# A change to a kernel

A Trainium2 kernel in Tile. Each change is traced through the code before it is run; then its result is given, and at the end why.

## The inputs

From the reference program:

~~~python
D_MODEL = 1024
BATCH = 1
SEQ = 1024
DEPTH = 2
DEC_BATCH = 8
DEC_SEQ = 1
PAST_LEN = 1024
PAGE_SIZE = 128
N_EVEN = (DEPTH + 1) // 2
N_ODD = DEPTH // 2
EPS = 1e-6
CONV_K = 4
ATT_HEADS = 8
ATT_HD = 64
ATT_W = ATT_HEADS * ATT_HD
ROT_DIM = ATT_HD // 4
ROPE_THETA = 500000.0
DILATION_PATTERNS = ((128, 1), (512, 4), (2048, 16))
WIN_MAX = max(w for w, _ in DILATION_PATTERNS)
SSD_HEADDIM = 64
SSD_INNER = D_MODEL
SSD_HEADS = SSD_INNER // SSD_HEADDIM
SSD_GROUPS = 2
SSD_STATE = 128
SSD_CHUNK = 128
SSD_CONV_CH = SSD_INNER + 2 * SSD_GROUPS * SSD_STATE
EVEN_SPLITS = (ATT_W, ATT_W, ATT_W, ATT_W, SSD_INNER, SSD_CONV_CH, SSD_HEADS)
EVEN_IN = sum(EVEN_SPLITS)
EVEN_MIX = ATT_W + SSD_INNER
MLSTM_INNER = 2 * D_MODEL
MLSTM_HEADS = 8
MLSTM_HD = MLSTM_INNER // MLSTM_HEADS
MLSTM_CHUNK = 128
ODD_SPLITS = (MLSTM_INNER, MLSTM_INNER, MLSTM_INNER, MLSTM_INNER, MLSTM_HEADS, MLSTM_HEADS, MLSTM_INNER)
ODD_IN = sum(ODD_SPLITS)
~~~

The reference program's inputs, by name, type and shape:

~~~text
x_prompt: float32 [1, 1024, 1024]
x_sample: float32 [8, 1, 1024]
cache_attn_k: float32 [1, 8, 1024, 8, 64]
cache_attn_v: float32 [1, 8, 1024, 8, 64]
state_ssd_conv: float32 [1, 8, 3, 1536]
state_ssd: float32 [1, 8, 16, 64, 128]
state_mlstm_conv: float32 [1, 8, 3, 4096]
state_mlstm_c: float32 [1, 8, 8, 256, 256]
state_mlstm_n: float32 [1, 8, 8, 256]
state_mlstm_m: float32 [1, 8, 8]
norm_w: float32 [2, 1024]
final_norm_w: float32 [1024]
w_in_even: float32 [1, 1024, 4624]
w_out_even: float32 [1, 1536, 1024]
ssd_conv_w: float32 [1, 4, 1536]
ssd_conv_b: float32 [1, 1536]
ssd_dt_bias: float32 [1, 16]
ssd_a_log: float32 [1, 16]
ssd_d: float32 [1, 16]
ssd_norm_w: float32 [1, 1024]
w_in_odd: float32 [1, 1024, 10256]
w_out_odd: float32 [1, 2048, 1024]
mlstm_conv_w: float32 [1, 4, 4096]
mlstm_conv_b: float32 [1, 4096]
mlstm_igate_b: float32 [1, 8]
mlstm_fgate_b: float32 [1, 8]
mlstm_norm_w: float32 [1, 2048]
~~~

## The kernel

This version passes the check below. Parts that the changes do not touch are left out, as marked.

~~~python
from collections import deque
from contextlib import ExitStack
import concourse.bass as bass
from concourse import mybir
F32 = mybir.dt.float32
F32R = mybir.dt.float32r
AF = mybir.ActivationFunctionType
ALU = mybir.AluOpType
AX = mybir.AxisListType
PSUM = bass.MemoryType.PSUM
DRAM = bass.MemoryType.DRAM
T = 1032
NP = 1024
NS = 8
CH = 344
W1 = 388
VC = 258
KB = 3
SLABS0 = 15
SLABS1 = 15
PS_MM = 3
EPS = 1e-6
PIECES = ((0, 128), (128, 128), (256, 256), (512, 520))
LOG1P = [1.0, 1.0 / 3, 1.0 / 5, 1.0 / 7, 1.0 / 9, 1.0 / 11, 1.0 / 13, 1.0 / 15]
def body(ctx, tc, I, O):
    nc = tc.nc
    V, A, G, PE = nc.vector, nc.scalar, nc.gpsimd, nc.tensor
    mult, add, sub, mx, mn = ALU.mult, ALU.add, ALU.subtract, ALU.max, ALU.min
    load = nc.sync.dma_start
    store = nc.sync.dma_start
    def pool(name, bufs=1, stack=ctx, **kw):
        return stack.enter_context(tc.tile_pool(name=name, bufs=bufs, **kw))
    gcst = pool("gcst")
    smg = pool("smg", 2)
    xpool = pool("xpool", 16)
    rawp = pool("rawp", 3)
    tmpp = pool("tmpp", 4)
    ps = pool("ps", 4, space=PSUM)
    dr = pool("dr", 1, space=DRAM)
    cur = {}
    def scope(tag, slabs):
        st = ctx.enter_context(ExitStack())
        cur["stack"] = st
        cur["cst"] = pool("cst" + tag, 1, st)
        cur["sm"] = pool("sm" + tag, 2, st)
        cur["slab"] = pool("slab" + tag, slabs, st)
        return st
    def S(name, dt=F32):
        return cur["slab"].tile([128, 1040], dt, tag="S", name=name)
    def XS(name, dt=F32R):
        return xpool.tile([128, 1040], dt, tag="X", name=name)
    def EP(name, dt=F32):
        return cur["ep"].tile([128, 1040], dt, tag="E", name=name)
    def SM(name, shape, bufs=2, dt=F32):
        return cur["sm"].tile(shape, dt, tag=name, name=name, bufs=bufs)
    def R(name, shape, bufs=2):
        return SM(name, shape, bufs, F32R)
    def MM(name="mm"):
        return ps.tile([128, 512], F32, tag="mm", name=name, bufs=PS_MM)
    def X(name="ax"):
        return ps.tile([128, 512], F32, tag="ax", name=name, bufs=8 - PS_MM)
    def TMP(name="tmp"):
        return tmpp.tile([128, 520], F32, tag="tmp", name=name)
    def D(name, shape):
        return dr.tile(shape, F32, name=name)
    def C(name, shape, src=None, p=None):
        t = (p or cur["cst"]).tile(shape, F32, name=name)
        if src is not None:
            load(t, src)
        return t
    def split(hi, lo, src, eng=V):
        A.copy(hi, src)
        eng.tensor_tensor(lo, src, hi.bitcast(F32), sub)
    def wsplit(src, n, th, tl, eng=V):
        raw = rawp.tile([128, 1040], F32, tag="raw", name="raw")
        load(raw[:, :n], src)
        split(th[:, :n], tl[:, :n], raw[:, :n], eng)
        return th, tl
    def mm3(out, terms):
        n = 3 * len(terms)
        i = 0
        for ah, al, bh, bl in terms:
            for l, r in ((ah, bh), (ah, bl), (al, bh)):
                PE.matmul(out, l, r, start=i == 0, stop=i == n - 1)
                i += 1
    class Weights:
        def __init__(self, srcs, engs=(V,), first=()):
            self.engs = deque(engs)
            self.first = deque(first)
            self.srcs = deque(srcs)
            self.ready = deque()
        def fetch(self):
            if self.srcs:
                src, n = self.srcs.popleft()
                p = cur["w"]
                th = p.tile([128, 1024], F32R, tag="wh", name="wh")
                tl = p.tile([128, 1024], F32R, tag="wl", name="wl")
                eng = self.first.popleft() if self.first else self.engs[0]
                self.ready.append(wsplit(src, n, th, tl, eng))
                self.engs.rotate(-1)
        def next(self, ahead=1):
            while len(self.ready) <= ahead and self.srcs:
                self.fetch()
            return self.ready.popleft()
    def proj_c(w, xh, xl, c):
        p = MM("pf")
        cs = slice(c * CH, (c + 1) * CH)
        terms = []
        for k in range(8):
            ws = slice(k * 128, (k + 1) * 128)
            terms.append((w[0][:, ws], w[1][:, ws], xh[k][:, cs], xl[k][:, cs]))
        mm3(p[:, :CH], terms)
        return p
    layer0 = scope("0", SLABS0)
    xs0 = []
    def x_load(c0, n):
        kk = 1024 // min(n, 512)
        tiles = [S(f"x{c0}").rearrange("p (j t) -> p j t", j=kk)[:, :, :n] if n == 520 else S(f"x{c0}")[:, : kk * n].rearrange("p (j t) -> p j t", j=kk) for _ in range(8 // kk)]
        for j, t in enumerate(tiles):
            load(t, I["xT"][:, j * kk : j * kk + kk, c0 : c0 + n])
        xs0.append(lambda k: tiles[k // kk][:, k % kk])
    x_load(*PIECES[0])
    ident = C("ident", [128, 128], I["ident"], gcst)
    normw = C("normw", [128, 2, 8], I["normw"], gcst)
    ones = C("ones", [128, 128], None, gcst)
    G.memset(ones, 1.0)
    mhalf = C("mhalf", [128, 16], None, gcst)
    G.memset(mhalf, -0.5)
    def blocks(n):
        w = 65 if n == 260 else 128
        return w, [(o, min(w, n - o)) for o in range(0, n, w)]
    def stat_r(accs, n, scale, post):
        p = X("pst")
        r = smg.tile([128, 8], F32, tag="str", name="str")
        w, bl = blocks(n)
        for j, (o, m) in enumerate(bl):
            for i, acc in enumerate(accs):
                PE.matmul(p[:m, j : j + 1], acc[:, o : o + m], ones[:, 0:1], start=i == 0, stop=i == len(accs) - 1)
        nb = n // w
        for m, js in ((w, slice(0, nb)), (n % w, slice(nb, nb + 1))):
            if m:
                rs = r[:m, js]
                V.tensor_scalar(rs, p[:m, js], scale, EPS, mult, add)
                G.tensor_tensor(rs, rs, mhalf[:m, js], ALU.pow)
                if post != 1.0:
                    V.tensor_scalar(rs, rs, post, None, mult)
        return r
    def r_bcast(r, n):
        out = []
        for j, (o, m) in enumerate(blocks(n)[1]):
            if o % 512 == 0:
                p = X("prb")
                out.append((o, min(512, n - o), p))
            dg = smg.tile([128, 128], F32, tag="dg", name="dg")
            V.tensor_scalar(dg[:m, :m], ident[:m, :m], r[:m, j : j + 1], None, mult)
            PE.matmul(p[:, o % 512 : o % 512 + m], ones[:m, :], dg[:m, :m], start=True, stop=True)
        return out
    def hsum(acc, src, first, dve=False):
        q = acc if first else TMP("sq")[:, : src.shape[-1]]
        if dve:
            V.tensor_tensor(q, src, src, mult)
        else:
            A.activation(q, src, AF.Square)
        if not first:
            V.tensor_tensor(acc, acc, q, add)
    def scaled(t, src, wcol, pbs):
        for o, w, p in pbs:
            V.scalar_tensor_tensor(t[:, o : o + w], src[:, o : o + w], wcol, p[:, :w], mult, mult)
    def sink(src, wcol, pbs, hi, lo, eng=V, xs=None):
        scaled(src, src, wcol, pbs)
        split(hi, lo, src, eng)
        if xs is not None:
            split(xs[:, 0:8], xs[:, 8:16], src[:, 512:520])
    def pairs(tiles):
        return lambda k, c0, w: tiles[k // 2][:, (k % 2) * 520 + c0 : (k % 2) * 520 + c0 + w]
    def gate_c(w, xh, xl, c, dst):
        p = proj_c(w, xh, xl, c)
        th = TMP("gth")
        A.activation(th[:, :CH], p[:, :CH], AF.Tanh, scale=0.5)
        V.scalar_tensor_tensor(dst, th[:, :CH], 1.0, p[:, :CH], add, mult)
    def conv_c(w, xh, xl, c, raw, samp):
        p = proj_c(w, xh, xl, c)
        if c < 2:
            A.copy(raw[:, 3 + c * CH : 3 + (c + 1) * CH], p[:, :CH])
        else:
            A.copy(raw[:, 3 + 2 * CH : 3 + NP], p[:, : CH - 8])
            V.tensor_copy(samp, p[:, CH - 8 : CH])
    def conv_tail(raw, o, w4, b1, tail):
        V.tensor_scalar(o[:, :NP], raw[:, 0:NP], w4[:, 0:1], b1, mult, add)
        for j in range(1, 4):
            V.scalar_tensor_tensor(o[:, :NP], raw[:, j : j + NP], w4[:, j : j + 1], o[:, :NP], mult, add)
        G.tensor_scalar(tail, raw[:, NP : NP + 3], 1.0, None, mult)
        A.activation(raw[:, :NP], o[:, :NP], AF.Tanh)
        V.scalar_tensor_tensor(o[:, :NP], raw[:, :NP], 1.0, o[:, :NP], add, mult)
    def conv_raw(raw=None):
        raw = S("craw") if raw is None else raw
        G.memset(raw[:, 0:3], 0.0)
        return raw
    def conv_sample(raws, hist, w, b, n, outconv):
        y = SM("csy", [128, n, 8], 1)
        t = SM("cst", [128, n, 8], 1)
        def wb(j):
            return w[:, :, j : j + 1].broadcast_to([128, n, 8])
        V.tensor_tensor(y, hist[:, :, 0, :], wb(0), mult)
        for j in range(1, 4):
            src = hist[:, :, j, :] if j < 3 else raws
            V.tensor_tensor(t, src, wb(j), mult)
            V.tensor_tensor(y, y, t, add)
        V.tensor_tensor(y, y, b.unsqueeze(2).broadcast_to([128, n, 8]), add)
        A.activation(t, y, AF.Tanh)
        V.scalar_tensor_tensor(t, t, 1.0, y, add, mult)
        store(outconv[:, :, 0:2, :], hist[:, :, 1:3, :])
        store(outconv[:, :, 2, :], raws)
        return t
    def softplus_neg(x, n, neg):
        sp = TMP("sp")
        a, e, u = (sp[:, j * 144 : j * 144 + n] for j in range(3))
        A.activation(e, x, AF.Abs)
        A.activation(e, e, AF.Exp, scale=-1.0)
        V.tensor_scalar(a, e, 2.0, None, add)
        V.reciprocal(a, a)
        V.tensor_tensor(e, e, a, mult)
        V.tensor_tensor(u, e, e, mult)
        V.tensor_scalar(a, u, LOG1P[7], None, mult)
        for c in LOG1P[6:0:-1]:
            V.scalar_tensor_tensor(a, a, c, u, add, mult)
        V.scalar_tensor_tensor(a, a, LOG1P[0], e, add, mult)
        if neg:
            V.tensor_scalar(x, x, 0.0, None, mn)
            V.scalar_tensor_tensor(x, a, -2.0, x, mult, add)
        else:
            V.tensor_scalar(x, x, 0.0, None, mx)
            V.scalar_tensor_tensor(x, a, 2.0, x, mult, add)
    xh = [XS(f"xh{k}") for k in range(8)]
    xl = [XS(f"xl{k}") for k in range(8)]
    w1stack = ctx.enter_context(ExitStack())
    w1p = pool("w1p", 5, w1stack)
    def w1_fetch(g, j):
        th = w1p.tile([128, 2 * W1], F32R, tag="w1h", name="w1h")
        tl = w1p.tile([128, 2 * W1], F32R, tag="w1l", name="w1l")
        return wsplit(I["w1"][g, j], 2 * W1, th, tl, (V, G)[j % 2])
    w1q = deque((g, j) for g in range(4) for j in range(4))
    w1r = deque()
    bg = deque()
    def bpump(n):
        for _ in range(n):
            if bg:
                bg.popleft()()
    def xn0_piece(i, c0, n):
        cs = slice(c0, c0 + n)
        box = {}
        def square(k):
            x = xs0[i](k)
            if i == 0:
                if k < 2:
                    box.setdefault("acc", []).append(TMP("acc")[:, :n])
                hsum(box["acc"][k % 2], x, k < 2, k % 2 == 1)
                return
            if k == 0:
                box["acc"] = [TMP("acc")[:, :n]]
            hsum(box["acc"][0], x, k == 0)
        def stat():
            box["r"] = stat_r(box["acc"], n, 1.0 / 1024, 1.0)
        def bcast():
            box["p"] = r_bcast(box["r"], n)
        def out(k):
            sink(xs0[i](k), normw[:, 0, k : k + 1], box["p"], xh[k][:, cs], xl[k][:, cs], (V, G)[k % 2])
        bg.extend(lambda k=k: square(k) for k in range(8))
        bg.extend([stat, bcast])
        bg.extend(lambda k=k: out(k) for k in range(8))
    for i, (c0, n) in enumerate(PIECES):
        xn0_piece(i, c0, n)
    bpump(8)
    for _ in range(2):
        w1r.append(w1_fetch(*w1q.popleft()))
    x_load(*PIECES[1])
    for _ in range(2):
        w1r.append(w1_fetch(*w1q.popleft()))
    for p in PIECES[2:]:
        x_load(*p)
    bpump(10)
    blkT = C("blkT", [16, 128], I["blkT"], gcst)
    tri = C("tri", [128, 128], I["tri"], gcst)
    fnw = C("fnw", [128, 8], I["fnw"], gcst)
    rot_c = C("rot_c", [128, 9, 16], I["rot_c"])
    rot_s = C("rot_s", [128, 9, 16], I["rot_s"])
    amask = S("amask")
    load(amask[:, :512], I["amask"])
    dtr = C("dtr", [128, 9, 16])
    G.memset(dtr, 0.0)
    scw = C("scw", [128, 12, 4], I["scw"])
    scb = C("scb", [128, 12], I["scb"])
    G.tensor_scalar(scw, scw, 0.5, None, mult)
    G.tensor_scalar(scb, scb, 0.5, None, mult)
    dsk = C("dsk", [128, 8], I["dsk"])
    snw = C("snw", [128, 8], I["snw"])
    qd = D("qd", [8, 512])
    kd = D("kd", [8, 512])
    vd = D("vd", [8, 512])
    ad = D("ad", [4, 128, NP])
    zd = D("zd", [12, 128, T])
    qT = [None] * 4
    kT = [None] * 4
    vt = [None] * 4
    side = deque()
    def pump(n=1):
        for _ in range(n):
            if side:
                side.popleft()()
    att_state = {}
    vc = [None] * 4
    vcd = [D(f"vcd{g}", [1024, 128]) for g in range(4)]
    def att_load(g):
        vv = vt[g][:, :1024].rearrange("p (b f) -> p b f", b=8)
        store(vcd[g].rearrange("(b p) f -> p b f", p=128), vv)
        store(O["av"].rearrange("(b p) f -> p b f", p=128)[:, :, g * 128 : g * 128 + 128], vv)
        vc[g] = S("vc")
        load(vc[g][:, :1024].rearrange("p (b q) -> p b q", b=2), vcd[g].rearrange("(b p r) f -> p b (r f)", b=2, r=4))
    def att_block(b, j):
        if j < 4:
            i = 4 * b + j
            n = 128 if i == 0 else 256
            return slice(128 * i, 128 * i + 128), slice(128 * i + 128 - n, 128 * i + 128), n, amask[:, 256 - n : 256]
        r = j - 4
        n = 128 * (b + 1)
        return slice(512 * b + r, 512 * b + 512, 4), slice(r, 512 * (b + 1), 4), n, amask[:, 512 - n : 512]
    def att_a(u, g, b, j):
        if j == 0:
            u["s"] = SM("ast", [128, 2, 4, 2, 2])
            u["P"] = []
        if j % 4 == 0:
            u["P"].append([S("P"), S("P")])
        qs, ks, n, mask = att_block(b, j)
        kind, x = divmod(j, 4)
        pp = []
        for h in range(2):
            hs = slice(h * 64, h * 64 + 64)
            p = X("pS")
            PE.matmul(p[:, :n], qT[g][hs, qs], kT[g][hs, ks], start=True, stop=True)
            pp.append(p)
        for h in range(2):
            P = u["P"][kind][h][:, x * 256 : x * 256 + n]
            st = u["s"][:, kind, x, h]
            V.tensor_tensor_reduce(P, pp[h][:, :n], mask, scale=1.0, scalar=1e30, op0=add, op1=mn, accum_out=st[:, 0:1])
            A.activation(P, P, AF.Exp, bias=st[:, 0:1], scale=-1.0, accum_out=st[:, 1:2])
    def att_x(u, g, b):
        own = u["s"]
        oth = u["o"] = SM("aot", [128, 2, 4, 2, 2])
        dst = D(f"sx{g}{b}", [2, 512, 4])
        store(dst[0].rearrange("(i p) v -> p i v", p=128), own[:, 0].rearrange("p i h v -> p i (h v)"))
        store(dst[1].rearrange("(p r) v -> p r v", r=4), own[:, 1].rearrange("p i h v -> p i (h v)"))
        load(oth[:, 0].rearrange("p i h v -> p i (h v)"), dst[1].rearrange("(i p) v -> p i v", p=128))
        load(oth[:, 1].rearrange("p i h v -> p i (h v)"), dst[0].rearrange("(p r) v -> p r v", r=4))
    def att_f(u, g, b):
        own, oth = (t.rearrange("p k i h v -> p (k i h) v") for t in (u["s"], u["o"]))
        t = SM("aft", [128, 4, 16])
        V.tensor_tensor(t[:, 2], own[:, :, 0], oth[:, :, 0], mn)
        V.tensor_tensor(t[:, 0], t[:, 2], own[:, :, 0], sub)
        V.tensor_tensor(t[:, 1], t[:, 2], oth[:, :, 0], sub)
        A.activation(t[:, 0:2], t[:, 0:2], AF.Exp)
        V.tensor_tensor(t[:, 2], t[:, 0], own[:, :, 1], mult)
        V.tensor_tensor(t[:, 3], t[:, 1], oth[:, :, 1], mult)
        V.tensor_tensor(t[:, 2], t[:, 2], t[:, 3], add)
        V.reciprocal(t[:, 2], t[:, 2])
        V.tensor_tensor(t[:, 0], t[:, 0], t[:, 2], mult)
        u["f"] = t[:, 0].rearrange("p (k i h) -> p k i h", k=2, h=2)
    def att_b(u, g, b, j):
        kind, x = divmod(j, 4)
        _, _, n, _ = att_block(b, j)
        if j == 0:
            u["po"] = X("pO")
        po = u["po"]
        pt = X("pT")
        for h in range(2):
            P = u["P"][kind][h][:, x * 256 : x * 256 + n]
            V.tensor_scalar(P, P, u["f"][:, kind, x, h : h + 1], None, mult)
            for k in range(0, n, 128):
                PE.transpose(pt[:, h * n + k : h * n + k + 128], P[:, k : k + 128], ident)
        PT = TMP("PT")
        if j % 2:
            A.copy(PT[:, : 2 * n], pt[:, : 2 * n])
        else:
            V.tensor_copy(PT[:, : 2 * n], pt[:, : 2 * n])
        nk = n // 128
        for k in range(nk):
            for h in range(2):
                if kind == 0:
                    o = (4 * b + x + 1 - nk + k) * 128
                    v = vt[g][:, o + h * 64 : o + h * 64 + 64]
                    qs = slice(x * 128, x * 128 + 128)
                else:
                    o = (k * 4 + x) * 128
                    v = vc[g][:, o + h * 64 : o + h * 64 + 64]
                    qs = slice(x, 512, 4)
                PE.matmul(po[h * 64 : h * 64 + 64, qs], v, PT[:, h * n + k * 128 : h * n + k * 128 + 128], start=j + k == 0, stop=j == 7 and k == nk - 1)
        if j == 7:
            t = TMP("at")
            A.copy(t[:, :512], po)
            store(ad[g][:, 512 * b : 512 * b + 512], t[:, :512])
    attq = deque()
    units = []
    for g in range(4):
        for b in range(2):
            u = {}
            prev = units[-1] if units else None
            ag = [lambda u=u, g=g, b=b, j=j: att_a(u, g, b, j) for j in range(8)]
            ag.append(lambda u=u, g=g, b=b: att_x(u, g, b))
            bq = prev[1] if prev else []
            bq_self = [lambda u=u, g=g, b=b: att_f(u, g, b)] + [lambda u=u, g=g, b=b, j=j: att_b(u, g, b, j) for j in range(8)]
            units.append((u, bq_self))
            seq = ag[:4] + bq[:5]
            for i in range(5):
                seq += ag[4 + i : 5 + i] + bq[5 + i : 6 + i]
            attq.append((g, seq))
    attq = deque((g, f) for g, seq in attq for f in seq)
    attq.extend((3, f) for f in units[-1][1])
    def att_pump(n, limit):
        for _ in range(n):
            if attq and attq[0][0] < limit:
                attq.popleft()[1]()
    def qkv_block(g, b, wp):
        m = 128 if b < 8 else 8
        c0 = b * 128
        p = MM("pq")
        terms = []
        for k in range(8):
            wv = slice((k % 2) * W1, (k % 2) * W1 + W1)
            terms.append((xh[k][:, c0 : c0 + m], xl[k][:, c0 : c0 + m], wp[k // 2][0][:, wv], wp[k // 2][1][:, wv]))
        mm3(p[:m, :W1], terms)
        qk = SM("qk", [128, 4, 64], 3)
        A.copy(qk[:m].rearrange("p a b -> p (a b)"), p[:m, 0:256])
        V.tensor_copy(dtr[:m, b, 4 * g : 4 * g + 4], p[:m, 384:388])
        ra = SM("ra", [128, 4, 16])
        cb = rot_c[:m, b : b + 1, :].broadcast_to([m, 4, 16])
        s1 = rot_s[:m, b : b + 1, 0:8].broadcast_to([m, 4, 8])
        s2 = rot_s[:m, b : b + 1, 8:16].broadcast_to([m, 4, 8])
        G.tensor_tensor(ra[:m, :, 0:8], qk[:m, :, 8:16], s1, mult)
        G.tensor_tensor(ra[:m, :, 8:16], qk[:m, :, 0:8], s2, mult)
        G.tensor_tensor(qk[:m, :, 0:16], qk[:m, :, 0:16], cb, mult)
        G.tensor_tensor(qk[:m, :, 0:16], qk[:m, :, 0:16], ra[:m], add)
        if b < 8:
            V.tensor_copy(vt[g][:, c0 : c0 + 128], p[:, 256:384])
            store(O["ak"][c0 : c0 + 128, g * 128 : g * 128 + 128], qk[:, 2:4, :].rearrange("p a b -> p (a b)"))
            return qk
        gs = slice(g * 128, g * 128 + 128)
        vs = SM("vs", [8, 128])
        A.copy(vs, p[:8, 256:384])
        store(O["aks"][:, gs], qk[:8, 2:4, :].rearrange("p a b -> p (a b)"))
        store(O["avs"][:, gs], vs)
        store(qd[:, gs], qk[:8, 0:2, :].rearrange("p a b -> p (a b)"))
        store(kd[:, gs], qk[:8, 2:4, :].rearrange("p a b -> p (a b)"))
        store(vd[:, gs], vs)
    def qk_T(g, b, qk):
        c0 = b * 128
        pt = X("pqk")
        for j in range(2):
            PE.transpose(pt[:, j * 128 : j * 128 + 128], qk[:, 2 * j : 2 * j + 2, :].rearrange("p a b -> p (a b)"), ident)
        A.activation(qT[g][:, c0 : c0 + 128], pt[:, 0:128], AF.Copy, scale=-0.125)
        V.tensor_copy(kT[g][:, c0 : c0 + 128], pt[:, 128:256])
    for g in range(4):
        while len(w1r) < 4:
            w1r.append(w1_fetch(*w1q.popleft()))
        wp = [w1r.popleft() for _ in range(4)]
        qT[g], kT[g], vt[g] = S("qT"), S("kT"), S("vt")
        prev = None
        for b in range(9):
            qk = qkv_block(g, b, wp)
            if prev is not None:
                qk_T(g, b - 1, prev)
            prev = qk
            if b == 7 and w1q:
                w1r.append(w1_fetch(*w1q.popleft()))
            att_pump(4, g)
            if g == 0 and b < 4:
                bpump((18, 18, 9, 9)[b])
        att_load(g)
    w1stack.close()
    wstack0 = ctx.enter_context(ExitStack())
    cur["w"] = pool("wp0", 2, wstack0)
    cur["ep"] = pool("ep0", 3, wstack0)
    eap = pool("eap", 2, wstack0)
    wq0 = Weights([(I["wf"][f], 1024) for f in range(24)])
    dtb = C("dtb", [128, 16], I["dtb"].partition_broadcast(128))
    alog = C("alog", [128, 16], I["alog"].partition_broadcast(128))
    dtf = dtr.rearrange("p a b -> p (a b)")
    dta = C("dta", [128, 9, 16])
    dtaf = dta.rearrange("p a b -> p (a b)")
    acum = C("acum", [128, 128])
    nacum = C("nacum", [128, 128])
    wl = C("wl", [128, 128])
    dec = C("dec", [128, 128])
    acd = D("acd", [128, 128])
    def dt_prep():
        V.tensor_tensor(dtr, dtr, dtb.unsqueeze(1).broadcast_to([128, 9, 16]), add)
        softplus_neg(dtf, 144, False)
        A.activation(alog, alog, AF.Exp)
        V.tensor_scalar(alog, alog, -1.0, None, mult)
        V.tensor_tensor(dta, dtr, alog.unsqueeze(1).broadcast_to([128, 9, 16]), mult)
        pac = X("pac")
        PE.matmul(pac[:, 0:128], tri, dtaf[:, 0:128], start=True, stop=True)
        PE.matmul(pac[:, 128:256], ones, dtaf[:, 0:128], start=True, stop=True)
        PE.matmul(pac[:, 256:384], dtaf[:, 0:128], tri, start=True, stop=True)
        V.tensor_copy(acum, pac[:, 0:128])
        V.tensor_scalar(nacum, acum, -1.0, None, mult)
        V.tensor_tensor(wl, pac[:, 128:256], acum, sub)
        A.activation(wl, wl, AF.Exp)
        V.tensor_tensor(wl, wl, dtf[:, 0:128], mult)
        A.activation(dec, pac[:, 128:256], AF.Exp)
        act_sb = smg.tile([128, 128], F32, tag="dg", name="act_sb")
        V.tensor_copy(act_sb, pac[:, 256:384])
        store(acd, act_sb)
    decm = C("decm", [128, 129], I["decm"])
    q_b = C("q_b", [128, 64])
    k_b = C("k_b", [128, 64])
    v_b = C("v_b", [128, 64])
    dsc = C("dsc", [128, 129])
    dao = C("dao", [128, 66])
    attd = D("attd", [8, 512])
    asamp = C("asamp", [128, 4, 8])
    def dec_prep():
        for t, src in ((q_b, qd), (k_b, kd), (v_b, vd)):
            for hf in range(2):
                load(t[hf * 64 : hf * 64 + 64], src.rearrange("b (h d) -> (b h) d", d=64))
    def dec_k(j):
        t = EP("dk")
        load(t[:, :1024], I["ck"][:, j * 1024 : j * 1024 + 1024])
        tv = t[:, :1024].rearrange("p (a b) -> p a b", b=64)
        G.tensor_tensor(tv, tv, q_b.unsqueeze(1).broadcast_to([128, 16, 64]), mult)
        V.reduce_sum(dsc[:, j * 16 : j * 16 + 16], tv, AX.X)
    def dec_soft():
        t = SM("dnk", [128, 64], 1)
        V.tensor_tensor(t, q_b, k_b, mult)
        V.reduce_sum(dsc[:, 128:129], t, AX.X)
        V.scalar_tensor_tensor(dsc, dsc, 0.125, decm, mult, add)
        V.reduce_max(dao[:, 65:66], dsc, AX.X)
        nm_ = SM("dnm", [128, 1], 1)
        V.tensor_scalar(nm_, dao[:, 65:66], -1.0, None, mult)
        A.activation(dsc, dsc, AF.Exp, bias=nm_, accum_out=dao[:, 64:65])
    def dec_v(j):
        t = EP("dv")
        load(t[:, :1024], I["cv"][:, j * 1024 : j * 1024 + 1024])
        tv = t[:, :1024].rearrange("p (a b) -> p a b", b=128)
        G.tensor_tensor(tv, tv, dsc[:, 0:128].unsqueeze(1).broadcast_to([128, 8, 128]), mult)
        V.reduce_sum(dao[:, j * 8 : j * 8 + 8], tv, AX.X)
    def dec_fin():
        V.scalar_tensor_tensor(dao[:, 0:64], v_b, dsc[:, 128:129], dao[:, 0:64], mult, add)
        o2 = SM("do2", [64, 66], 1)
        load(o2, dao[64:128])
        e = SM("de", [64, 4], 1)
        V.tensor_tensor(e[:, 0:1], dao[0:64, 65:66], o2[:, 65:66], mx)
        V.tensor_tensor(e[:, 1:2], dao[0:64, 65:66], e[:, 0:1], sub)
        V.tensor_tensor(e[:, 2:3], o2[:, 65:66], e[:, 0:1], sub)
        A.activation(e[:, 1:3], e[:, 1:3], AF.Exp)
        V.tensor_scalar(o2[:, 0:65], o2[:, 0:65], e[:, 2:3], None, mult)
        V.scalar_tensor_tensor(o2[:, 0:65], dao[0:64, 0:65], e[:, 1:2], o2[:, 0:65], mult, add)
        V.reciprocal(e[:, 3:4], o2[:, 64:65])
        V.tensor_scalar(o2[:, 0:64], o2[:, 0:64], e[:, 3:4], None, mult)
        store(attd.rearrange("b (h d) -> (b h) d", d=64), o2[:, 0:64])
        o3 = TMP("do3")[:8, :512]
        load(o3, attd)
        att_state["o3"] = o3
    def dec_fin2():
        o3 = att_state["o3"]
        p = X("pda")
        for g in range(4):
            PE.transpose(p[:, g * 8 : g * 8 + 8], o3[:, g * 128 : g * 128 + 128], ident[:8, :8])
        V.tensor_copy(asamp.rearrange("p a b -> p (a b)"), p[:, 0:32])
    dq = deque([dec_prep])
    dq.extend(lambda j=j: dec_k(j) for j in range(8))
    dq.append(dec_soft)
    dq.extend(lambda j=j: dec_v(j) for j in range(8))
    dq.append(dec_fin)
    def rest():
        pass
    def dpump(n):
        for _ in range(n):
            if dq:
                dq.popleft()()
    scs = C("scs", [128, 12, 3, 8], I["scs"])
    xbs = C("xbs", [128, 12, 8])
    cvo = C("cvo", [128, 12, 3])
    xbc = []
    for f in range(12):
        w = wq0.next()
        raw = conv_raw()
        o = S("cout")
        for c in range(3):
            conv_c(w, xh, xl, c, raw, xbs[:, f])
            if f < 6:
                att_pump(2, 4)
            if f > 3:
                dpump(1)
        conv_tail(raw, o, scw[:, f], scb[:, f : f + 1], cvo[:, f])
        xbc.append(o)
        if f == 5:
            att_pump(80, 4)
        if f == 7:
            dt_prep()
    xy, bc = xbc[:8], xbc[8:]
    store(O["sconv"], cvo)
    st = C("ssdst", [128, 1040])
    ssd_state = {}
    def ssd_prep(c, g):
        tok = slice(c * 128, c * 128 + 128)
        g0 = c * 16 + g * 8
        E = EP("sE")[:, :1024]
        load(E, acd[g0 : g0 + 8, :].rearrange("h i -> (h i)").partition_broadcast(128))
        Ev = E.rearrange("p (h i) -> p h i", h=8)
        Bt, Ct = bc[g], bc[2 + g]
        ea = None
        if c > 0:
            ea = eap.tile([128, 512], F32, tag="ea", name="ea")
            for u in range(2):
                src = acd[g0 : g0 + 8, :].rearrange("(j u) i -> u j i", u=2)[u]
                load(ea[u * 64 : u * 64 + 64].rearrange("p (j i) -> p j i", j=4), src.partition_broadcast(64))
        G.affine_select(Ev, Ev, [[0, 8], [1, 128]], ALU.is_ge, -1e30, base=0, channel_multiplier=-1)
        for h in range(8):
            A.activation(Ev[:, h], Ev[:, h], AF.Exp, bias=nacum[:, g0 + h : g0 + h + 1])
        if c > 0:
            A.activation(ea, ea, AF.Exp)
        pc = X("pcb")
        PE.matmul(pc[:, 0:128], Bt[:, tok], Ct[:, tok], start=True, stop=True)
        PE.transpose(pc[:, 128:256], Bt[:, tok], ident)
        V.tensor_tensor(Ev, Ev, pc[:, 0:128].unsqueeze(1).broadcast_to([128, 8, 128]), mult)
        bt = SM("sbt", [128, 128])
        A.copy(bt, pc[:, 128:256])
        px = X("pxt")
        for j in range(4):
            PE.transpose(px[:, j * 128 : j * 128 + 128], xy[4 * g + j][:, tok], ident)
        xx = S("sx")
        gi = slice(g0, g0 + 8)
        xd = xx[:, 0:512].rearrange("p (h d) -> p h d", h=8)
        xw = xx[:, 512:1024].rearrange("p (h d) -> p h d", h=8)
        pxv = px.rearrange("p (h d) -> p h d", h=8)
        V.tensor_tensor(xd, pxv, dtf[:, gi].unsqueeze(2).broadcast_to([128, 8, 64]), mult)
        V.tensor_tensor(xw, pxv, wl[:, gi].unsqueeze(2).broadcast_to([128, 8, 64]), mult)
        ssd_state[c, g] = (Ev, ea, bt, xx, xd)
    def ssd_main(c, g):
        tok = slice(c * 128, c * 128 + 128)
        gi = slice(c * 16 + g * 8, c * 16 + g * 8 + 8)
        Ev, ea, bt, xx, xd = ssd_state.pop((c, g))
        py = X("py")
        for j in range(4):
            for hh in range(2):
                h = 2 * j + hh
                o = py[hh * 64 : hh * 64 + 64, j * 128 : j * 128 + 128]
                PE.matmul(o, xd[:, h], Ev[:, h], start=True, stop=True)
        if c > 0:
            pi = X("pi")
            for j in range(4):
                PE.matmul(pi[:, j * 128 : j * 128 + 128], st[:, g * 512 + j * 128 : g * 512 + j * 128 + 128], bc[2 + g][:, tok], start=True, stop=True)
        pl = X("psl")
        PE.matmul(pl, bt, xx[:, 512:1024], start=True, stop=True)
        sg = st[:, g * 512 : g * 512 + 512]
        if c > 0:
            V.tensor_tensor(ea, pi, ea, mult)
        if c == 0:
            V.tensor_copy(sg, pl)
        else:
            sv = sg.rearrange("p (h d) -> p h d", h=8)
            V.tensor_tensor(sv, sv, dec[:, gi].unsqueeze(2).broadcast_to([128, 8, 64]), mult)
            V.tensor_tensor(sg, sg, pl, add)
        for j in range(4):
            f = 4 * g + j
            V.scalar_tensor_tensor(xy[f][:, tok], xy[f][:, tok], dsk[:, f : f + 1], py[:, j * 128 : j * 128 + 128], mult, add)
            if c > 0:
                G.tensor_tensor(xy[f][:, tok], xy[f][:, tok], ea[:, j * 128 : j * 128 + 128], add)
    x_b = C("x_b", [128, 64])
    y_b = C("y_b", [128, 64])
    BC_b = C("BC_b", [128, 256])
    B_b, C_b = BC_b[:, 0:128], BC_b[:, 128:256]
    dsc2 = C("dsc2", [128, 4])
    sxd = D("sxd", [64, 128])
    sdd = D("sdd", [8, 32])
    syd = D("syd", [8, 1024])
    def dss_prep():
# ... lines 677 to 684 left out
        t2 = smg.tile([128, 128], F32, tag="dg", name="dst2")[:64]
# ... lines 686 to 700 left out
    def dss_step(j):
# ... lines 702 to 705 left out
        for u in range(2):
            o = TMP("dso")[:, :512]
            ov = o.rearrange("p (a b) -> p a b", b=128)
            tu = t[:, u * 512 : u * 512 + 512]
# ... lines 710 to 715 left out
    def dss_fin():
        V.scalar_tensor_tensor(y_b, x_b, dsc2[:, 2:3], y_b, mult, add)
        store(syd.rearrange("b (h d) -> (b h) d", d=64), y_b)
    def dss_load():
        o3 = rawp.tile([128, 1040], F32, tag="raw", name="so3")[:8, :1024]
        load(o3, syd)
        att_state["o3"] = o3
    def dss_fin2():
        o3 = att_state["o3"]
        p = X("psy")
        for f in range(8):
            PE.transpose(p[:, f * 8 : f * 8 + 8], o3[:, f * 128 : f * 128 + 128], ident[:8, :8])
        for f in range(8):
            V.tensor_copy(xy[f][:, NP:T], p[:, f * 8 : f * 8 + 8])
# ... lines 730 to 735 left out
    def mix_y(hv, alloc):
        n = 520 if hv else 512
        c0 = 512 * hv
        box = {}
        zs = deque()
        def zload(f):
            z = TMP("zl") if hv else eap.tile([128, 512], F32, tag="ea", name="zl")
            load(z[:, :n], zd[f, :, c0 : c0 + n])
            zs.append(z)
        def gate(f):
            y = xy[f][:, c0 : c0 + n]
            if f == 0:
                zload(0)
            if f < 7:
                zload(f + 1)
            V.tensor_tensor(y, y, zs.popleft()[:, :n], mult)
            if f == 0:
                box["acc"] = SM("yac", [128, 520], 1)[:, :n]
            hsum(box["acc"], y, f == 0)
        def stat():
            box["r"] = stat_r([box["acc"]], n, 0.25 / 1024, 0.5)
        def bcast():
            box["p"] = r_bcast(box["r"], n)
        def out(k):
            if k % 2 == 0:
                for u in range(2):
                    yop[hv][u].append(alloc(k // 2, u))
            hi, lo = (pairs(yop[hv][u])(k, 0, n) for u in range(2))
            sink(xy[k][:, c0 : c0 + n], snw[:, k : k + 1], box["p"], hi, lo)
        bg.extend(lambda f=f: gate(f) for f in range(8))
        bg.extend([rest, rest, stat, rest, bcast])
        bg.extend(lambda k=k: out(k) for k in range(8))
    def mix_att(hv, src, ps_):
        n = 520 if hv else 512
        for p in ps_:
            for u in range(2):
                aop[hv][u].append(XS("ao"))
            r, hi, lo = (t.rearrange("p (j t) -> p j t", j=2)[:, :, :n] for t in (src(p), aop[hv][0][p], aop[hv][1][p]))
            split(hi, lo, r)
    def out_f(wq, nk, ops, hv, res, dst, done=None):
        n = 520 if hv else 512
        r = TMP("res")
        load(r[:, :n], res)
        if dst is None:
            dst = r
        pieces = ((0, 264, MM("po")), (264, 256, X("po"))) if hv else ((0, 512, MM("po")),)
        def mms(i, wt, piece):
            c0, m, p = piece
            w, o = wt
            ah, al = (ops[hv][u](i, c0, m) for u in range(2))
            ws = slice(o, o + 128)
            for q, (wt, at) in enumerate(((w[0], ah), (w[0], al), (w[1], ah))):
                PE.matmul(p[:, :m], wt[:, ws], at, start=i == 0 and q == 0, stop=i == nk - 1 and q == 2)
        def evac(piece):
            c0, m, p = piece
            V.tensor_tensor(dst[:, c0 : c0 + m], p[:, :m], r[:, c0 : c0 + m], add)
# ... lines 792 to 813 left out
    def wstream(wts):
        st_ = {"n": 0}
        def get(i):
            if st_["n"] % 8 == 0:
                st_["w"] = wts.next()
            o = (st_["n"] % 8) * 128
            st_["n"] += 1
            return st_["w"], o
        return get
    sq = deque((c, g) for c in range(8) for g in range(2))
    pend = deque()
    def ssd_pump(n=1):
        for _ in range(n):
            if sq:
                k = sq.popleft()
                ssd_prep(*k)
                pend.append(k)
            if len(pend) > 1 or (pend and not sq):
                ssd_main(*pend.popleft())
# ... lines 833 to 835 left out
    for f in range(12):
# ... lines 837 to 847 left out
        for c in range(3):
            t = TMP("gz")
            c0 = c * CH
            if f >= 8:
                a = TMP("al")
                n = min(CH, NP - c0)
                load(a[:, :n], ad[f - 8, :, c0 : c0 + n])
# ... lines 855 to 872 left out
            if c > 0:
                n = max(512 - c0, 0)
                V.scalar_tensor_tensor(t[:, n:CH], t[:, n:CH], 0.5, a[:, n:CH], mult, mult)
                store(zd[f][:, c0 + n : c0 + CH], t[:, n:CH])
            bpump(2)
    bpump(40)
    mix_att(0, lambda p: gA[p], (0, 1))
    def operand(hv, u):
        def f(i, c0, w):
            if i < 8:
                return pairs(yop[hv][u])(i, c0, w)
            return pairs(aop[hv][u])(i - 8, c0, w)
        return f
    xsm = gcst.tile([128, 8, 16], F32R, name="xsm")
    hacc = st
    xh1, xl1 = [], []
    def xn1_piece(hv, src):
        n = 520 if hv else 512
        c0 = 512 * hv
        box = {}
        def stat():
            box["r"] = stat_r([hacc[:, hv * 520 : hv * 520 + n]], n, 1.0 / 1024, 1.0)
        def bcast():
            box["p"] = r_bcast(box["r"], n)
        def out(k):
            if hv == 0:
                xh1.append(XS(f"yh{k}"))
                xl1.append(XS(f"yl{k}"))
            hi, lo = (t[k][:, c0 : c0 + n] for t in (xh1, xl1))
            sink(src(k)[:, :n], normw[:, 1, k : k + 1], box["p"], hi, lo, G if hv and k % 4 < 3 else V, xsm[:, k] if hv else None)
        bg.extend([stat, bcast])
        bg.extend(lambda k=k: out(k) for k in range(8))
    def h1_reload(k):
        t = eap.tile([128, 512], F32, tag="ea", name="h1r")
        load(t, h1d[k][:, 0:512])
        return t
    def attB(p):
        r = rawp.tile([128, 1040], F32, tag="raw", name="atB")
        load(r.rearrange("p (j t) -> p j t", j=2), zd[8 + 2 * p : 10 + 2 * p, :, 512:T].rearrange("j p t -> p j t"))
        return r
# ... lines 913 to 915 left out
    for hv in range(2):
# ... lines 917 to 920 left out
        for f in range(8):
# ... lines 922 to 925 left out
            if hv == 0:
                if f == 0:
                    mix_y(1, lambda k, u: S("mh", F32R))
                if f < 7:
                    bpump(4)
                if f in (4, 6):
                    mix_att(1, attB, (f // 2 - 2,))
            elif f == 1:
                xn1_piece(0, h1_reload)
            if hv and f > 1:
                bpump(2)
    xn1_piece(1, lambda k: pairs(h1)(k, 0, 520))
    bpump(40)
    xh, xl = xh1, xl1
    wstack0.close()
# ... lines 941 to 944 left out
    gb = C("gb", [128, 16], I["gb"].partition_broadcast(128))
    wgr = TMP("wgr")[:, :128].rearrange("p (a b) -> p a b", b=16)
    load(wgr, I["wg"])
    wgs = cur["cst"].tile([128, 8, 32], F32R, name="wgs")
# ... lines 949 to 976 left out
    def gates_c(c):
        p = MM("pg")
        cs = slice(c * CH, (c + 1) * CH)
        for k in range(8):
            PE.matmul(p[:32, :CH], wgs[:, k], xh[k][:, cs], start=k == 0, stop=False)
            PE.matmul(p[:32, :CH], wgs[:, k], xl[k][:, cs], start=False, stop=k == 7)
        A.copy(g32[:32, cs], p[:32, :CH])
    def gates():
# ... lines 985 to 1006 left out
        PE.transpose(pa[:64, 0:128], av, ident)
        gp = [TMP("gp")[:64, :128] for j in range(2)]
        V.tensor_copy(gp[0], pa[:64, 0:128])
        for j in range(7):
# ... lines 1011 to 1027 left out
        V.tensor_scalar(gmax, gmax, mpc, None, mx)
        nmu = TMP("nmu")[:64, :128]
        V.tensor_scalar(nmu, gmax, -1.0, None, mult)
        store(mud[0], nmu)
# ... lines 1032 to 1055 left out
    def head_norm(x, d, m, half):
        V.reciprocal(d[:, 1:2], d[:, 0:1])
        if half != 1.0:
            V.tensor_scalar(d[:, 1:2], d[:, 1:2], half, None, mult)
        bs = SM("mbs", [128, 8], 3)[:m]
        V.bn_stats(bs[:, 0:6], x)
        V.bn_aggr(bs[:, 6:8], bs[:, 0:6])
        V.tensor_scalar(d[:, 2:3], bs[:, 7:8], d[:, 1:2], d[:, 1:2], mult, mult)
        G.tensor_scalar(d[:, 2:3], d[:, 2:3], EPS, None, add)
        G.tensor_tensor(d[:, 2:3], d[:, 2:3], mhalf[:m, 0:1], ALU.pow)
        G.tensor_tensor(d[:, 2:3], d[:, 2:3], d[:, 1:2], mult)
        V.tensor_scalar(x, x, bs[:, 6:7], d[:, 2:3], sub, mult)
    def ml_prep(hd, c):
# ... lines 1069 to 1071 left out
        E = SM("mE", [128, 128], 3)
# ... lines 1073 to 1130 left out
    def ml_out(hd, c):
        h = hd["h"]
        tok = slice(c * 128, c * 128 + 128)
        x = hd["x", c]
        pH = X("mH")
        for j in range(2):
            PE.transpose(pH[:, j * 128 : j * 128 + 128], x[:, j * 128 : j * 128 + 128], ident)
        hT = SM("mhT", [128, 2, 128])
        for j in range(2):
            V.scalar_tensor_tensor(hT[:, j], pH[:, j * 128 : j * 128 + 128], mnw[:, 2 * h + j : 2 * h + j + 1], hd["z"][j][:, tok], mult, mult)
        store(hTd[2 * h : 2 * h + 2, :, tok].rearrange("j p t -> p j t"), hT)
    def dml_group(g):
        v32 = SM("v32", [16, 264], 1)
        o32 = SM("o32", [16, 256], 1)
        v2 = TMP("v2")[:16, :512].rearrange("p (j e) -> p j e", j=2)
        for j, t in ((0, v32), (1, o32)):
            load(t[:, 0:256], svo[0, j, g].rearrange("b h e -> (b h) e"))
# ... lines 1148 to 1192 left out
        def fin():
            pr = X("pdr")
            PE.matmul(pr[:16, 0:258], blk, num[:, 0:258], start=True, stop=True)
            d = SM("dd32", [16, 6], 1)
            V.tensor_copy(d[:, 4:6], pr[:16, 256:258])
            V.tensor_scalar(d[:, 0:1], d[:, 4:5], -1.0, d[:, 5:6], mult, mx)
            V.tensor_tensor(d[:, 0:1], d[:, 0:1], d[:, 4:5], mx)
            A.activation(o32, o32, AF.Tanh, scale=0.5)
            V.scalar_tensor_tensor(o32, o32, 1.0, pr[:16, 0:256], add, mult)
            head_norm(o32, d, 16, 0.5)
        def fin2():
            ph = X("pdh")
            for j in range(2):
                PE.transpose(ph[:, j * 16 : j * 16 + 16], o32[:, j * 128 : j * 128 + 128], ident[:16, :16])
            for h2 in range(2):
                for j in range(2):
                    t_ = 2 * (2 * g + h2) + j
                    pv = ph[:, j * 16 : j * 16 + 16].rearrange("p (b h) -> p h b", h=2)[:, h2]
                    V.scalar_tensor_tensor(hss[:, t_], pv, mnw[:, t_ : t_ + 1], szs[:, t_], mult, mult)
# ... lines 1212 to 1215 left out
    def wv_fetch(n):
        for _ in range(n):
            h, j = wvp.popleft()
            wvr.append(wsplit(I["wvo"][h, j], 1024, S("wvh", F32R), S("wvl", F32R), G))
    def vo_block(hd, c, wv):
# ... lines 1221 to 1235 left out
        else:
            for k in range(8):
                o = (k % 2) * 512
                for u in range(2):
                    PE.matmul(p[:16], xsm[:, k], wv[k // 2][u][:, o : o + 512], start=k == 0 and u == 0, stop=k == 7 and u == 1)
            vo8 = TMP("vo8")[:, :512]
            A.copy(vo8[:16], p[:16])
            for u in range(2):
                for j in range(2):
                    store(svo[u, j, g, :, h2], vo8[u * 8 : u * 8 + 8, j * 256 : j * 256 + 256])
    def mstage(hd, c):
        if c < 8:
            ml_prep(hd, c)
        if 1 <= c <= 8:
            ml_main(hd, c - 1)
        if 2 <= c <= 9:
            ml_out(hd, c - 2)
    def head_end(hd):
        h = hd["h"]
        for j in range(2):
            store(O["mc"][h, j * 128 : j * 128 + 128], hd["C"][:, j, 0:256])
        V.tensor_scalar(nout[:, 2 * h : 2 * h + 2], hd["C"][:, :, 256], 0.5, None, mult)
    tail = deque()
    for h in range(8):
# ... lines 1260 to 1262 left out
        for jj in range(2):
            if h == 0 and jj == 0:
                wts = [wq1.next(1), wq1.next(0)]
                raws = [conv_raw(rawp.tile([128, 1040], F32, tag="raw", name="craw")) for _ in range(2)]
# ... lines 1267 to 1307 left out
        for c in range(9):
            vo_block(hd, c, wv)
            if c == 1:
                p = X("pms")
                PE.transpose(p[:32, 0:128], t.rearrange("p a b -> p (a b)"), ident)
                t2 = TMP("mst2")[:32, :128]
                V.tensor_copy(t2, p[:32, 0:128])
                for j in range(4):
                    store(sqk[j // 2, g, :, h2, (j % 2) * 128 : (j % 2) * 128 + 128], t2[j * 8 : j * 8 + 8])
            mstage(hd, c)
        tail.append(lambda hd=hd: mstage(hd, 9))
        tail.append(lambda hd=hd: head_end(hd))
# ... lines 1320 to 1323 left out
    def hT_load(hv, ks):
        for k in ks:
            r = S("hld") if hv else rawp.tile([128, 1040], F32, tag="raw", name="hld")
            rv = r.rearrange("p (j t) -> p j t", j=2)
            load(rv[:, :, :512], hTd[2 * k : 2 * k + 2, :, 512 * hv : 512 * hv + 512].rearrange("j p t -> p j t"))
            hld.append(rv)
# ... lines 1330 to 1352 left out
    yacc = S("yacc")
    box = {}
    def fin_norm(hv, o, n, sq=[]):
        c0 = 512 * hv + o
        y2 = box[hv]
        bx = {}
        def stat():
            bx["r"] = stat_r([yacc[:, hv * 520 + o : hv * 520 + o + n]] + sq, n, 1.0 / 1024, 1.0)
        def bcast():
            bx["p"] = r_bcast(bx["r"], n)
        def one(k):
            if k % 2 == 0:
                bx["t"] = S("fin")
            t = bx["t"].rearrange("p (j t) -> p j t", j=2)[:, :, :n]
            scaled(t[:, k % 2], pairs(y2)(k, o, n), fnw[:, k : k + 1], bx["p"])
            if k % 2:
                store(O["yT"][:, k - 1 : k + 1, c0 : c0 + n], t)
        return [stat, bcast] + [lambda k=k: one(k) for k in range(8)]
    def last(dst, o, n):
        sq = TMP("sq")[:, :n]
        A.activation(sq, dst[:, o : o + n], AF.Square)
        return fin_norm(1, o, n, [sq])
    ops = [[pairs(m) for m in mixA], [pairs(m) for m in mixB]]
    wst = wstream(wqf)
    for hv in range(2):
        n = 520 if hv else 512
        c0 = 512 * hv
        y2 = box[hv] = []
        for f in range(8):
            if f % 2 == 0:
                y2.append(S("y2"))
            dst = pairs(y2)(f, 0, n)
            if hv and f == 7:
                bpump(40)
                out_f(wst, 16, ops, hv, h1d[f][:, c0 : c0 + n], dst, last)
                continue
            out_f(wst, 16, ops, hv, h1d[f][:, c0 : c0 + n], dst)
            hsum(yacc[:, hv * 520 : hv * 520 + n], dst, f == 0)
            pump(2)
            bpump(2)
            if hv == 0 and f == 5:
                hT_load(1, range(3))
# ... lines 1395 to 1406 left out
def host_inputs(inp):
# ... lines 1408 to 1412 left out
    def cols(v, n):
        return c(v.reshape(n, 128).T)
# ... lines 1415 to 1425 left out
    def ftiles(w):
        k, n = w.shape
        return w.reshape(k // 128, 128, n // 128, 128).transpose(2, 1, 0, 3).reshape(n // 128, 128, k)
# ... lines 1429 to 1438 left out
    d["ddp"] = c(np.tile(dd, 8).reshape(128, 1))
# ... lines 1440 to 1449 left out
    def count(dist):
        return ((dist >= 0) & (dist <= 128)).astype(int) + ((dist >= 0) & (dist <= 512) & (dist % 4 == 0)) + ((dist >= 0) & (dist <= 2048) & (dist % 16 == 0))
    def lnc(dist):
        n = count(dist)
        return np.where(n > 0, np.log(np.maximum(n, 1)), -1e30).astype(f32)
# ... lines 1455 to 1497 left out
OUTS = {
# ... lines 1499 to 1545 left out
def kernel(**inputs):
# ... lines 1547 to 1553 left out
    for n, a in arrays.items():
        feed["in_" + n] = a
        I[n] = nc.dram_tensor("in_" + n, a.shape, F32, kind="ExternalInput").ap()
    for n, shape in OUTS.items():
        O[n] = nc.dram_tensor("out_" + n, shape, F32, kind="ExternalOutput").ap()
# ... lines 1559 to 1563 left out
~~~

## The check

Each version is built for the chip and then run in the instruction-level simulator with its race detector on. The run must end, and the outputs must be finite and agree with the reference within bounds. A version can fail by a data race, a semaphore race, a deadlock, NaN or inf, wrong values, a read of memory that it has not written, or a refusal by the build. The simulator fills memory that was never written with NaN and refuses most reads of bytes that still belong to an earlier tile. Tile gives a tile its slot at its first write; tiles of one tag take their slots in the order in which the code first writes them, while other ready work may be reordered; a deadlock over slots is found when the kernel is built.

## Change 1, to the kernel above

~~~diff
--- before.py
+++ after.py
@@ -472,7 +472,7 @@
                 w1r.append(w1_fetch(*w1q.popleft()))
             att_pump(4, g)
             if g == 0 and b < 4:
-                bpump((18, 18, 9, 9)[b])
+                bpump((14, 14, 13, 13)[b])
         att_load(g)
     w1stack.close()
     wstack0 = ctx.enter_context(ExitStack())
~~~

### Trace

1. The diff has one hunk, in the `for g in range(4)` / `for b in range(9)` loop. For g = 0 and b < 4 the counts given to `bpump` change from (18, 18, 9, 9) to (14, 14, 13, 13). This touches how far the `bg` queue has been traced when each `qkv_block(0, b, wp)` is traced: `xh`/`xl` (tag X), TMP accumulators (tag tmp, 4 slots), `str` and `dg` in `smg`, and PSUM tag ax (5 slots). No shape or operand changes.

2. Contents of `bg`. `xn0_piece` appends 8 `square`, then `stat`, `bcast`, then 8 `out`: 18 entries per piece. Four pieces give 72. Before the loop, `bpump(8)` and `bpump(10)` take 18, which is exactly piece 0, columns 0..127. The remainder is 54 entries: piece 1 (columns 128..255), piece 2 (256..511), piece 3 (512..1031).

3. Totals. Old: 18+18+9+9 = 54. New: 14+14+13+13 = 54. Nothing is left over for later pumps, so the end state of the queue agrees. The totals are not the issue; the intermediate points have to be checked.

4. Do longer-lived buffers run out of slots? Piece 1 is now suspended after four `out` calls, with its `prb` bank live across `qk_T(0, 0, ...)`, which takes one `X("pqk")`. Piece 2 is suspended after `bcast` with its own `prb` live. For these two pieces at most one `prb` plus one or two `pqk` are needed against 5 ax slots. Piece 3 is suspended after five squares with one TMP `acc` live; between pumps `att_pump(4, 0)` runs nothing because its limit is 0, and `qkv_block` uses no TMP. `str` is consumed by `bcast` directly after `stat`. No slot cycle appears here.

5. Order within one trip. The code calls `qk = qkv_block(g, b, wp)` first, then `qk_T` for b-1, and `bpump` last. So block b sees only what was pumped through trip b-1. `qkv_block` reads `xh[k][:, c0 : c0 + m], xl[k][:, c0 : c0 + m]` for all k in 0..7, with c0 = 128b.

6. Trip b = 0 reads columns 0..127, written by piece 0. This is complete. The pump then takes 14 entries of piece 1: 8 squares, stat, bcast, and `out(0)` to `out(3)`.

7. Trip b = 1 reads columns 128..255 of all eight `xh` and `xl` tiles. Who has written them? Only `out(k)` of piece 1, through `sink(..., xh[k][:, cs], xl[k][:, cs], ...)` with cs = 128..255, and only for k = 0..3. For k = 4..7 the writers are still in `bg`. Could another line have written those bytes? Piece 0 wrote columns 0..127 of those tiles, and no memset touches them. `xpool` has 16 slots and these 16 tiles are its first users, so nothing older lies there. The matmuls with k = 4 to 7 therefore read 128 never-written columns.

8. Could Tile's dependency tracking repair this by holding the matmul until the later `out(4)`? Dependencies follow traced accesses: a read traced before a write makes the write wait for the read, not the reverse. The later `A.copy(hi, src)` is ordered after the matmul, so the unwritten read stands on every schedule.

9. Trip b = 1 then pumps 14, for a running 28: the last 4 outs of piece 1 and 10 entries of piece 2, which are its squares, stat and bcast. Trip b = 2 reads columns 256..383, where no `out` of piece 2 has been traced, so all eight k are unwritten there. Under the old counts, 36 entries would have completed piece 2 by this point.

10. Trip b = 2 pumps 13, running 41: piece 2 complete plus 5 squares of piece 3. Trip b = 3 reads columns 384..511, which are written. Its pump reaches 54, so piece 3 is complete before b = 4 reads from column 512. Trips 3 to 8 are sound.

11. How does it show first? Those bytes hold the simulator's NaN fill. The access that meets it is the PE read of `xh[4][:, 128:256]` in block 1, before any value reaches PSUM, `qk` or `O["ak"]`. NaN downstream would be the consequence; the read of unwritten memory comes first. There is no race, since the later writes are ordered behind the reads.

12. Weighing. Slots and totals close. The reads in trips b = 1 and b = 2 precede their writers in program order, and this is certain on every schedule. The forecast is a failure by reading never-written memory, with NaN as the less likely label for the same fault.

Verdict before the run: it reads memory that it has not written, or goes out of bounds (chance of passing: 2 in 100).

### Result

The version read memory that it had not written, or went out of bounds.

~~~text
RuntimeError: Attempt to read data for sbuf tensor xh0_94 (id: 11) accessed memory that's uninitialized
~~~

## Trying a fix

Step 9 covers `xh0` in block 2; step 7's same slip starts only at `xh[4]`. The suffix 94 and id 11 only label the tensor. Both blocks need eight more `bg` entries; adding them to the prologue `bpump(10)` keeps the changed counts.

~~~diff
--- before.py
+++ after.py
@@ -279,5 +279,5 @@
     for p in PIECES[2:]:
         x_load(*p)
-    bpump(10)
+    bpump(18)
     blkT = C("blkT", [16, 128], I["blkT"], gcst)
     tri = C("tri", [128, 128], I["tri"], gcst)
~~~

After the prologue and trip 0, 40 entries are traced, past piece 1's 36; after trip 1, 54, exactly piece 2's end; trip 2 gives 67 and trip 3 the final 72, `bpump` stopping on an empty queue. All `out` calls precede their readers. The new risk is slots: one `acc` across block 0 or 1, and two `prb` banks beside `qk_T` in trip 3, which fit four tmp and five ax slots. A pass is very likely. Chance of passing: 94 in 100.

The patched version passed the check.

The run confirms that eight entries moved into the prologue bring every `out` before its readers; the patched version was not run on a chip. This cures the fault and keeps the four new counts, but trip 3 now pumps only 5 entries, so the spread is less even. "Both blocks need eight more" is wrong: block 1 lacked four, block 2 eight. Raising the first two counts to 18 would also mend it.

## Why change 1 failed

A read waits only for writers traced before it, and each block is traced before its own trip's `bpump`. The rule comes from the code order and is borne out by the runs. The original counts protected these lines: they finished the second piece before block 1 and the third before block 2. A chip would be harmed too (not run): the matmul would multiply whatever SBUF held.

The trace in hindsight. Steps 5 to 9 decided it: the counts 14 and 28 set against the columns each block reads.

Step 11 is false in "The access that meets it is the PE read of `xh[4][:, 128:256]` in block 1". The message names `xh0`, and by step 6's own count `out(0)` of piece 1 is traced before block 1, so the tile points to block 2 at columns 256..383. That read waits for no out, and was likely scheduled while block 1's matmuls still waited for theirs; block 1's first matmul comes before it, since `mm` tiles are first written in code order.

The result settles that the fault shows as an unwritten read, ahead of any NaN report. It also bears out step 4's finding of no slot cycle: a deadlock over slots is found when the kernel is built, and this version got as far as the simulator. The patched version passed with the four counts unchanged, so what mattered was the running total before each block.

To carry over. When the counts that pump a deferred queue change, compare the running total before each consumer with the entry that last writes its columns, for every k, even if the grand total is unchanged. Ready reads with no traced writer may be scheduled first, so the tile reported need not be the first in code order.
